# A change to a kernel

A Trainium2 kernel in raw Bass. Each change is traced through the code before it is run; then its result is given, and at the end why.

## The inputs

From the reference program:

~~~python
D_MODEL = 2048
BATCH = 1
SEQ = 256
DEPTH = 1
HEAD_DIM = 128
N_HEADS_A = 8
N_HEADS_B = 8
D_A = N_HEADS_A * HEAD_DIM
D_B = N_HEADS_B * HEAD_DIM
D_MIX = D_A + D_B
IDX_HEADS = 16
IDX_DIM = 64
DSA_TOPK_MAX = 256
MOBA_BLOCK = 256
MOBA_TOPK_MAX = 3
DSA_Q_CHUNK = 64
MOBA_Q_CHUNK = 16
RMS_EPS = 1e-6
NEG_INF = -1e30
COL_WIDTHS = [D_A, D_A, D_A, D_A,
              IDX_HEADS * IDX_DIM, IDX_DIM, IDX_HEADS,
              D_B, D_B, D_B, D_B]
D_IN = sum(COL_WIDTHS)
COL_SPLITS = [int(s) for s in np.cumsum(COL_WIDTHS)[:-1]]
D_MIX_2 = D_MODEL
RWKV_HEAD = 64
RWKV_WIDTH = D_MIX_2 // 2
RWKV_HEADS = RWKV_WIDTH // RWKV_HEAD
DECAY_LORA = 64
AAA_LORA = 64
GATE_LORA = 160
GN_EPS = 64e-5
QK_NOPE = 128
QK_ROPE = 64
V_HEAD = 128
MLA_WIDTH = D_MIX_2 - RWKV_WIDTH
MLA_HEADS = MLA_WIDTH // V_HEAD
Q_LORA = 512
KV_LORA = 512
ROPE_THETA = 10000.0
Q_BLOCK = 128
D_FF = 5632
CONV_W = 3
NORM_EPS = 1e-6
NEG_INF_2 = -1e30
D_IN_2 = sum(IN_SPLITS)
def setup_inputs(seed=0):
    out = dict(first_inputs(seed))
    for name, value in second_inputs(seed + 1).items():
        if name != "x":
            out[name + "_2"] = value
    return out
def setup_inputs(seed=0):
    import zlib
    import numpy as np
    out = dict(_drawn_inputs(seed))
    spreads = {}
    factors = {'b_ada': 5.589,
     'g_norm': 4.218,
     'q_norm_a': 8.0,
     'k_norm_a': 8.0,
     'k_norm_idx': 5.782,
     'q_norm_b': 8.0,
     'k_norm_b': 8.0,
     'rwkv_w2_2': 64.0,
     'rwkv_k_k_2': 27.481,
     'rwkv_gn_w_2': 16.184,
     'rwkv_gn_b_2': 45.61,
     'mla_q_norm_g_2': 8.0,
     'mla_kv_norm_g_2': 5.574,
     'ffn_conv_b_2': 27.61,
     'rwkv_k_a_2': 5.085,
     'rwkv_r_k_2': 3.729,
     'ffn_norm_g_2': 7.636}
    for name, (base, spread) in spreads.items():
        noise = np.random.default_rng([zlib.crc32(name.encode()), seed]).standard_normal(out[name].shape)
        drawn = base * np.exp(spread * noise) if base else spread * noise
        out[name] = jnp.asarray(drawn.astype(out[name].dtype))
    for name, factor in factors.items():
        out[name] = (out[name] * factor).astype(out[name].dtype)
    return out
~~~

## The kernel

This version passes the check below. Parts that the changes do not touch are left out, as marked.

~~~python
from contextlib import ExitStack
from itertools import islice
import numpy as np
import concourse.bass as bass
from concourse import mybir
F32 = mybir.dt.float32
F32R = mybir.dt.float32r
I32 = mybir.dt.int32
ALU = mybir.AluOpType
ACT = mybir.ActivationFunctionType
AX_X = mybir.AxisListType.X
ds = bass.ds
P = 128
L = 256
TT = L // P
D = 2048
# ... lines 17 to 19 left out
D_A = HEADS * DH
# ... lines 21 to 34 left out
N = 64
C = 64
NCH = L // C
# ... lines 38 to 47 left out
VEC = {}
# ... lines 49 to 59 left out
        row = 0
# ... lines 61 to 65 left out
class Chain:
    def __init__(self, eng, sem):
        self.eng, self.sem, self.n, self.i, self.per = eng, sem, 0, None, 0
    def value(self):
        return self.n if self.i is None else self.i * self.per + self.n
    def mark(self, ins):
        ins.then_inc(self.sem, 1)
        self.n += 1
        return ins
    def wait(self):
        self.eng.wait_ge(self.sem, self.value())
# ... lines 77 to 80 left out
        self.i, self.per, self.start = i, per, self.n
# ... lines 82 to 84 left out
class Steps:
    def __init__(self, sem, names):
        self.sem, self.names, self.at = sem, names, 0
    def mark(self, ins, name):
        assert self.names[self.at % len(self.names)] == name, (self.names[self.at % len(self.names)], name)
        self.at += 1
        ins.then_inc(self.sem, 1)
    def again(self, times, names):
        self.at += times * names
    def wait_turn(self, eng, name, step, i, per):
        eng.wait_ge(self.sem, i * per + (step * len(self.names) + (self.names.index(name) + 1)))
    def wait(self, eng, name, step):
        eng.wait_ge(self.sem, step * len(self.names) + (self.names.index(name) + 1))
def build(nc, a, out):
    ctx = ExitStack()
    with ctx:
# ... lines 101 to 104 left out
        BANK = [ctx.enter_context(nc.psum_tensor(f"bank{i}", [P, 512], F32)) for i in range(8)]
# ... lines 106 to 109 left out
        X = sb("X", 0, TT, D)
# ... lines 111 to 115 left out
        YR = sb("YR", 20480, 8, L)
# ... lines 117 to 129 left out
        def at(off, *shape):
            n = int(np.prod(shape))
            assert off + n <= ARENA, (off, n)
            v = arena[:, off:off + n]
            used[0] = off + n
            if len(shape) == 1:
                return v
            names = "abcd"[:len(shape)]
            return v.rearrange(f"p ({' '.join(names)}) -> p {' '.join(names)}",
                               **{m: s for m, s in zip(names[1:], shape[1:])})
        def col(name, j=0, n=1):
            g, row, _ = VEC[name]
# ... lines 142 to 160 left out
        Z1 = at(4096, 2, TT, D_A)
        QT = at(8192, 2, HEADS, L)
        KTT = at(12288, 2, HEADS, L)
# ... lines 164 to 198 left out
        RK = at(7168, 8, L)
        PT2 = at(24224, 2, SPAN)
        CQ = at(9472, 4, LORA)
        YM = at(9472, TT, 1024)
        KPE = at(11520, TT, ROPE)
        CT = at(11648, 8, L)
        QN = at(13696, HEADS, L)
        KN = at(15744, HEADS, L)
# ... lines 207 to 233 left out
        chunk_start = at(25252, L)
        YMT = at(7168, 8, L)
        heads4 = lambda v: v.rearrange("p (q n) -> p q n", q=4)
        heads4x2 = lambda v: v.rearrange("p (q two n) -> p q two n", q=4, two=2)
        LBr, AKr = ([[heads4x2(half1[:, 2048 * par + o + 512 * s_:2048 * par + o + 512 * (s_ + 1)]) for s_ in range(2)]
                     for par in range(2)] for o in (0, 1024))
        BKt = [[half1[:, 4096 + 512 * s_:4096 + 512 * (s_ + 1)] for s_ in range(2)], [at(21504 + 512 * s_, 512) for s_ in range(2)]]
# ... lines 241 to 247 stand in the diff
        low_block, fold_tmp = masks[:, 768:896].rearrange("p (two n) -> p two n", two=2), masks[:, 896:960]
        upto_diag, below = low_block[:, 0, :], low_block[:, 1, :]
        level0 = masks[:, 960:1024]
        I2 = masks[:, 1024:1088]
        head_ones = masks[:, 1088:1216]
        head_cols = head_ones.rearrange("p (h m) -> p h m", h=2)[:, :, 0]
        end_s = small[:, 264:296].rearrange("p (f c) -> p f c", c=NCH)
        mid_s = small[:, 296:328].rearrange("p (f c) -> p f c", c=NCH)
        fac = small[:, 328:360].rearrange("p (f c) -> p f c", c=NCH)
# ... lines 257 to 329 left out
        pe_step, act_step, dve_step = sem("pe_step"), sem("act_step"), sem("dve_step")
        pe_state, act_state, dve_state = sem("pe_state"), sem("act_state"), sem("dve_state")
        pe_new_state, act_tokens = sem("pe_new_state"), sem("act_tokens")
# ... lines 333 to 371 left out
        def attention_act(act, heads, base, S_sb, Pr, PTs, beside=lambda h: None):
# ... lines 373 to 380 left out
            def turn(h):
# ... lines 382 to 384 left out
                act.activation(PTs[:, h % 2, :], BANK[2 + h % 2][:, 0:SPAN], ACT.Copy).then_inc(probsT_taken, 1)
# ... lines 386 to 420 left out
        def load_params(eng, names):
            for name, _ in names:
# ... lines 423 to 496 left out
        def lows_before(n):
            split = [m for m in range(n) if not whole(m)]
            both = sum(shared(m) for m in split)
            return 2 * len(split) - both, both
        def low_part(eng, n, s, more, ready, fine=False):
            w = (s, width_of(n), tiles_of(n))
            eng.wait_ge(hi_ready, more * 2 + (2 * nth(n) + s + 1))
            lo, raw, hi = (half(*v, *w) for v in (low_of(n), raw_of(n), high_of(n)))
            for k in ((slice(0, 1), slice(1, 2)) if fine else (slice(0, 2),)):
                last = eng.tensor_tensor(lo[:, k, :], raw[:, k, :], hi[:, k, :], ALU.subtract)
            last.then_inc(ready, 1)
# ... lines 508 to 524 stand in the diff
        dve_state_names = both("Sum") + both("S")
        def view(tensor, at_slot, width, k=PK):
            return tensor[:, at_slot, :].rearrange("p (k n) -> p k n", k=k)[:, :, 0:width]
        def half(tensor, at_slot, s, width, k):
            return view(tensor, at_slot, width, k)[:, s * k // 2:(s + 1) * k // 2, :]
        @block.sync
        def _(sp):
            def load(n, src, width, k=PK, shift=0):
# ... lines 533 to 571 left out
            sp.dma_start(kin_g, a["k_norm_idx"][0:1, :].to_broadcast([P, IDX_DIM])).then_inc(params_in, 16)
# ... lines 573 to 580 left out
            with sp.Fori(2, 8) as j:
                chunk(n_br, w_in, j * CH, CH, shift=j * PIECES)
            with sp.Fori(0, 8) as j:
# ... lines 584 to 586 left out
            with sp.Fori(0, 4) as i:
# ... lines 588 to 592 left out
            with sp.Fori(0, 6) as i:
# ... lines 594 to 604 left out
            for m, (c, q) in enumerate(WO2_ORDER):
                if m == 1:
                    sp.wait_ge(probsT_ready, 3 * HEADS)
                elif m == 3:
# ... lines 609 to 611 left out
            with sp.Fori(0, FF // CH) as i:
# ... lines 613 to 621 left out
            with sp.Fori(1, FT // PK - 1) as i:
# ... lines 623 to 626 left out
            for n, (t, s) in enumerate(((0, 0), (0, 1), (1, 1))):
                sp.wait_ge(fin_ready, n + 1)
                o = slice(s * D // 2, (s + 1) * D // 2)
# ... lines 630 to 632 left out
        def _(pool):
# ... lines 634 to 655 left out
            def lows(first, end):
                with pool.Fori(0, (end - first) // PIECES) as i:
# ... lines 658 to 668 left out
            own.link(pool.memset(I2, 0.0))
            own.link(pool.memset(head_ones, 0.0))
            own.link(pool.affine_select(out=I2, in_=I2, compare_op=ALU.not_equal, fill=1.0, base=0,
                                        pattern=[[-1, N]], channel_multiplier=1))
            own.link(pool.affine_select(out=I2, in_=I2, compare_op=ALU.not_equal, fill=1.0, base=-N,
                                        pattern=[[-1, N]], channel_multiplier=1))
            for h in range(2):
                own.link(pool.memset(head_ones[h * N:(h + 1) * N, h * N:(h + 1) * N], 1.0))
            own.link(pool.memset(chunk_start, 1.0))
            pool.memset(chunk_start.rearrange("p (c t) -> p c t", t=C)[:, :, 0], 0.0).then_inc(rw_masks, 1)
            R_, K_, V_ = RKV[:, 0:8], RKV[:, 8:16], RKV[:, 16:24]
# ... lines 680 to 694 left out
            for f in range(8):
                ins = pool.tensor_scalar(RK[:, f, :], RK[:, f, :], col("rwkv_r_k_2", f), None, ALU.mult)
            ins.then_inc(rk_ready, 1)
# ... lines 698 to 700 left out
            def fold(dst, src):
                own.link(pool.tensor_tensor(dst, src[:, 0:N], src[:, N:2 * N], ALU.add))
            def half_blocks(dst, compare):
                own.link(pool.affine_select(out=block_tmp, in_=head_ones, compare_op=compare, fill=0.0, base=0,
                                            pattern=[[1, P]], channel_multiplier=-1))
                fold(dst, block_tmp)
            half_blocks(below, ALU.is_gt)
            half_blocks(upto_diag, ALU.is_ge)
            def level_mask(dst, b, odd):
# ... lines 710 to 714 left out
                                            pattern=[[-2 * b, nb], [0, b]], channel_multiplier=1))
                own.link(pool.affine_select(out=v, in_=v, compare_op=ALU.is_ge, fill=0.0, base=at_row + b - 1,
                                            pattern=[[2 * b, nb], [0, b]], channel_multiplier=-1))
                fold(dst, block_tmp)
            level_mask(level0, 1, 0)
            for m in range(LEVELS):
                level_mask(level[m], 1 << m, 1)
            pool.memset(small[:, 508:509], 0.0).then_inc(scan_masks, 1)
# ... lines 723 to 733 stand in the diff
                    D_.wait(pool, f"LB_{s}", c)
                    below_level(1, s, c)
                    if c >= 2:
                        S_.wait(pool, f"U_{s}", c - 2)
                    z = Zi[c % 2][s]
                    L_.mark(pool.tensor_tensor(z, LBr[c % 2][s][:, :, 1, :], level[0].unsqueeze(1).to_broadcast([P, 4, N]),
                                               ALU.mult), f"Zm_{s}")
                    L_.wait(pool, f"Zm_{s}", c)
                    L_.mark(pool.tensor_tensor(z, z, I2.unsqueeze(1).to_broadcast([P, 4, N]), ALU.add), f"Z0_{s}")
                for m in range(2, LEVELS):
# ... lines 744 to 746 left out
            for g in range(4):
                v = head_sel.rearrange("p (h m) -> p h m", h=2)
                own.link(pool.affine_select(out=v, in_=v, compare_op=ALU.not_equal, fill=1.0, base=-32 * g,
                                            pattern=[[-16, 2], [0, N]], channel_multiplier=1))
            pool.memset(small[:, 509:510], 0.0).then_inc(sel_set, 1)
            for g in range(4):
                k = slice(8 + 2 * g, 10 + 2 * g)
# ... lines 754 to 765 left out
        def _(pe):
            def highs(n, s, more=0):
                pe.wait_ge(hi_ready, more * 2 + (2 * nth(n) + s + 1))
            def split(n, k, more=0, pk=PK):
# ... lines 770 to 772 left out
                elif k % (pk // 2) == 0:
                    pe.wait_ge(lo_ready, more * (1 if shared(n) else 2) + (by_pool + k // (pk // 2) + 1))
            def done(k, last, pk=PK):
                if k == pk // 2 - 1:
                    last.then_inc(half_done, 1)
                elif k == pk - 1:
# ... lines 779 to 785 left out
            def high_product(out, hx, kk, t, w, start):
                o = slice(t * P, (t + 1) * P)
# ... lines 788 to 811 left out
            def feat_chunk(n, pair, width, more=0, begin=lambda kk: None, pk=PK):
                for q in range(KT // pk):
                    wh, wl = view(WH, nth(n + q) % 2, width, pk), view(WL, (n + q) % NSLOT, width, pk)
                    for k in range(pk):
# ... lines 816 to 818 left out
                        for f in range(width // P):
                            o = slice(f * P, (f + 1) * P)
# ... lines 821 to 845 left out
            def ada_piece(n, k, bank):
                arrived(n)
                for g in range(4):
                    o = slice(32 * g, 32 * g + 32)
                    last = pe.matmul(bank[o, :], CW[:, k, :], WR[:, n % NSLOT, g * CH:(g + 1) * CH], start=k == 0,
# ... lines 851 to 915 left out
            def to_feature(src, g, first, base, scaled=False):
                bank = BANK[first + (base + g) % 2]
# ... lines 918 to 1205 left out
            def sums_and_gates(h):
                if 2 <= h < 6:
                    bonus_sum(h - 2)
                elif h >= 6:
# ... lines 1210 to 1219 left out
            P_ = Steps(pe_step, pe_names)
            A_, D_, L_ = Steps(act_step, act_names), Steps(dve_step, dve_names), Steps(pool_step, pool_names)
            S_, AS_, DS_ = Steps(pe_state, pe_state_names), Steps(act_state, act_state_names), Steps(dve_state, dve_state_names)
            N_, B_ = Steps(pe_new_state, both("S")), Steps(act_tokens, both("BK"))
            halves = (slice(0, N), slice(N, P))
            swapped = halves[::-1]
            chunk_of = lambda v, c: v[:, :, c * C:(c + 1) * C]
            def each(s, bank, c0, width, *terms, swap=False, qs=range(4)):
                o = BANK[4 * s + bank][:, c0:c0 + 4 * width].rearrange("p (q n) -> p q n", q=4)
                for q in qs:
                    for n, (x, y) in enumerate(terms):
                        for h, to in zip(halves, swapped if swap else halves):
                            yield pe.matmul(o[to, q, :], x(h, q), y(h, q), start=(n == 0), stop=(n == len(terms) - 1))
            def four(*where, **how):
                for last in each(*where, **how):
                    pass
                return last
            def in_turn(one, other, ratio=1):
                other_last = None
                for last in one:
                    for other_last in islice(other, ratio):
                        pass
                for other_last in other:
                    pass
                return last, other_last
# ... lines 1245 to 1248 left out
            def of_pair(v):
                return lambda h, q: v[h, q, :]
            unit = lambda h, q: I2[h, :]
            def state_part(name, s, c, qs=range(4)):
                par = c % 2
                ak = lambda i: (lambda h, q: AKr[par][s][h, q, i, :])
                lb = lambda i: (lambda h, q: LBr[par][s][h, q, i, :])
                tok = lambda i: (lambda h, q: BKt[par][s][h, (4 * i + q) * N:(4 * i + q + 1) * N])
                r_, a_ = of_set(chunk_of(RA[:, 0], c), s), of_set(chunk_of(KKn, c), s)
                state, u, v = of_pair(ST[par][s]), of_pair(Us[s]), of_pair(Vp[par][s])
                if name == "P1":
                    return each(s, 2, 0, N, *([(a_, state)] if c else []), (ak(1), v), swap=True, qs=qs)
                if name == "U":
                    return each(s, 2, 4 * N, N, (of_pair(Zi[par][s]), of_pair(P1[s])), swap=True, qs=qs)
# ... lines 1263 to 1268 stand in the diff
                    if c >= 1:
                        DS_.wait(pe, f"S_{s}", c - 1)
                        AS_.wait(pe, f"Y_{s}", c - 1)
                    else:
# ... lines 1273 to 1279 stand in the diff
                    B_.wait(pe, f"BK_{s}", c + 1)
# ... lines 1281 to 1295 stand in the diff
                a_, b_, k_, v_ = (chunk_of(v, c) for v in (KKn, Bv, RKV[:, 8:16], RKV[:, 16:24]))
                for s in range(2):
                    lb = each(s, 0, 0, 2 * C, (of_set(b_, s), of_set_ra(c, s)))
                    if c == 0:
                        for last in lb:
                            pass
                    else:
                        state_wait("P1", s, c - 1)
                        last, p1_last = in_turn(lb, state_part("P1", s, c - 1), ratio=1 if c == 1 else 2)
                    P_.mark(last, f"LB_{s}")
                    if c >= 1:
# ... lines 1307 to 1313 stand in the diff
                    if c == 0:
                        for last in ak:
                            pass
                    else:
                        state_wait("U", s, c - 1)
                        last, u_last = in_turn(ak, state_part("U", s, c - 1))
                    P_.mark(last, f"AK_{s}")
                    if c >= 1:
                        S_.mark(u_last, f"U_{s}")
# ... lines 1323 to 1331 stand in the diff
                        for last in state_part("S", s, c - 1):
                            pass
                        N_.mark(last, f"S_{s}")
# ... lines 1335 to 1380 stand in the diff
                    for last in state_part(name, s, NCH - 1):
                        pass
                    S_.mark(last, f"{name}_{s}")
            for s in range(2):
                AS_.wait(pe, f"Y_{s}", NCH - 1)
            pe.wait_ge(g_copied, 4)
            for g in range(4):
# ... lines 1388 to 1394 left out
            def y_spread():
                pe.wait_ge(y_rstd_sq, 1)
                pe.wait_ge(sel_set, 1)
                for g in range(4):
                    o = slice(32 * g, 32 * g + 32)
# ... lines 1400 to 1454 left out
            with pe.Fori(1, FF // CH) as i:
                gate_up(i)
            def down(g, first, final, more=0):
                pe.wait_ge(a_ready, more + (g + 1))
                for c in range(4):
# ... lines 1460 to 1463 left out
                    for s in range(2):
                        ks = range(s * PK // 2, (s + 1) * PK // 2)
                        highs(n, s, more * PIECES)
                        for k in ks:
                            for t in range(TT):
                                o = slice(t * P, (t + 1) * P)
# ... lines 1470 to 1480 left out
            with pe.Fori(0, 4) as i:
# ... lines 1482 to 1485 left out
            for t in range(TT):
                o = slice(t * P, (t + 1) * P)
# ... lines 1488 to 1497 left out
        def _(act):
            own = Chain(act, act_chain_s)
            act.dma_start(c_rows[0:KT, :], a["c"][0].rearrange("(a n) -> a n", n=P)).then_inc(c_in, 16)
            for t in range(TT):
                act.dma_start(X[:, t, :], a["x"][0, t * P:(t + 1) * P, :]).then_inc(x_in, 16)
            def high(n, more=0, first=lambda s: None):
                for s in range(2):
# ... lines 1505 to 1515 left out
                    act.activation(half(WH, nth(n) % 2, *w), half(WR, n % NSLOT, *w), ACT.Copy).then_inc(hi_ready, 1)
# ... lines 1517 to 1521 left out
            def read_chunk(n, pair, dsts, func=ACT.Copy, more=0, width=CH, parts=P):
                act.wait_ge(piece_done, more + (n + PIECES))
                for t, dst in enumerate(dsts):
                    act.activation(dst, BANK[2 * pair + t][0:parts, 0:width], func).then_inc(act_took, 1)
# ... lines 1526 to 1530 left out
            for t in range(TT):
                act.activation(XN[t], X[:, t, :], ACT.Square, accum_out=ss[:, t:t + 1]).then_inc(ssq_ready, 1)
# ... lines 1533 to 1535 left out
            act.activation(XN[1], X[:, 1, :], ACT.Copy, scale=rstd[:, 1:2]).then_inc(xn_ready, 1)
            def take_in(g):
                act.wait_ge(xT_ready, g + 1)
                act.activation(xT[:, 2 * g:2 * g + 2, :].rearrange("p f n -> p (f n)"), BANK[TURN_BANK[g]][:, :],
                               ACT.Copy).then_inc(xT_taken, 2)
# ... lines 1541 to 1554 left out
            def take_split(hf, groups, base, ht, n, gains=None, biases=None):
                for g in range(groups):
# ... lines 1557 to 1561 left out
                    for f in range(2):
                        k = 2 * g + f
                        src = BANK[4 + (base + g) % 2][:, f * L:(f + 1) * L]
                        if biases:
                            ins = act.activation(hf[:, g % 2, f, :], src, ACT.Identity, bias=biases[k], scale=gains[k])
                        else:
                            ins = act.activation(hf[:, g % 2, f, :], src, ACT.Copy, scale=gains[k] if gains else 1.0)
                        ins.then_inc(xT_taken, 1)
                high(n + 3)
            for e in range(8):
# ... lines 1572 to 1575 left out
                act.activation(mod_row, BANK[0][:, :], ACT.Copy).then_inc(row_took, 1)
# ... lines 1577 to 1580 left out
                if e == 7:
                    act.wait_ge(piece_done, key_at(3) + 1)
                    act.activation(KIT, BANK[1][:, 0:L], ACT.Copy).then_inc(kiT_taken, 1)
# ... lines 1584 to 1589 left out
            def take_stage(i):
                act.wait_ge(half_done, nth(pair_at(7, i)) + 1)
                for t in range(TT):
                    act.activation(stage[:, i, t, :], BANK[2 + t][:, :], ACT.Copy).then_inc(act_took, 1)
            def take_queries(j):
                act.wait_ge(piece_done, pair_at(7, j) + 1)
                for t in range(TT):
                    act.activation(QI[:, 4 * j + 2 * t:4 * j + 2 * t + 2, :].rearrange("p a n -> p (a n)"),
                                   BANK[4 + 2 * j + t][:, :], ACT.Copy).then_inc(act_took, 1)
# ... lines 1599 to 1602 left out
            def take_heads(b, c):
                act.wait_ge(headT_ready, b * 4 + c + 1)
                dst = QT if c < 2 else KTT
# ... lines 1606 to 1611 left out
            for t in range(TT):
                act.activation(KI[:, t, :], BANK[0][:, t * P:t * P + KW], ACT.Copy).then_inc(act_took, 1)
# ... lines 1614 to 1623 left out
            act.activation(KB.rearrange("p a n -> p (a n)"), BANK[4][:, :], ACT.Copy).then_inc(kb_ready, 1)
# ... lines 1625 to 1661 left out
            act.dma_start(gate_row, a["b_ada"][0:1, 2 * D:3 * D].to_broadcast([P, D])).then_inc(bgate_in, 16)
            def take_y(g):
                act.wait_ge(xT_ready, 8 + g + 1)
                act.activation(HH[:, 2 * g:2 * g + 2, :].rearrange("p k n -> p (k n)"), y_bank(g)[:, :],
                               ACT.Copy).then_inc(xT_taken, 2)
            def gate_then_high(h):
                if h in Y_TURNS:
                    take_y(Y_TURNS.index(h))
                if h == 2 * HEADS - 1:
                    act.wait_ge(piece_done, n_gate + KT)
                    act.activation(gate_sum, BANK[0][:, :], ACT.Copy).then_inc(row_took, 1)
# ... lines 1673 to 1681 left out
            def squares(c, junk, base):
                for t in range(TT):
                    act.wait_ge(x_updated, base + 2 * c + t + 1)
                    act.activation(junk[:, t, c * CH:(c + 1) * CH], X[:, t, c * CH:(c + 1) * CH], ACT.Square,
# ... lines 1686 to 1711 left out
            for j in range(3):
                rest_then_next(n_c + PIECES * j)
                act.wait_ge(piece_done, n_c + PIECES * (j + 1))
                for t in range(TT):
                    for (b0, b1), which, (c0, c1) in C_PARTS[j]:
                        dst = KPE[:, t, :] if which == 2 else CQ[:, 2 * which + t, c0:c1]
                        ins = act.activation(dst, BANK[2 * (2, 1, 2)[j] + t][:, b0:b1], ACT.Copy, scale=rstd[:, t:t + 1])
                    ins.then_inc(act_took, 1)
# ... lines 1720 to 1734 left out
            def low_rank_out(r):
# ... lines 1736 to 1739 left out
                dst, bias = ((Lw, "rwkv_w0_2"), (Bv, "rwkv_a0_2"))[r // 4]
                for f in range(2):
                    k = 2 * (r % 4) + f
                    act.activation(dst[:, k, :], BANK[r][:, f * L:(f + 1) * L], ACT.Sigmoid,
# ... lines 1744 to 1752 left out
            for part in range(4):
                dst, o = (QN, KN)[part // 2], 4 * (part % 2)
                act.wait_ge(lora_ready, part + 1)
                for t in range(TT):
                    act.activation(dst[:, o + 2 * t:o + 2 * t + 2, :].rearrange("p a n -> p (a n)"), BANK[t][:, :],
                                   ACT.Copy, scale=scale if part < 2 else 1.0).then_inc(act_took, 1)
                act.wait_ge(piece_done, n_uq + 2 * (part + 1))
                for t in range(TT):
                    if part < 2:
                        act.activation(QPE[:, t, part * 256:(part + 1) * 256], BANK[2 + t][:, 0:256], ACT.Copy,
                                       scale=scale).then_inc(act_took, 1)
                    else:
                        act.activation(VM[:, t, (part - 2) * CH:(part - 1) * CH], BANK[2 + t][:, :],
                                       ACT.Copy).then_inc(act_took, 1)
# ... lines 1767 to 1769 left out
                elif part == 1:
# ... lines 1771 to 1774 left out
                elif part == 2:
# ... lines 1776 to 1782 left out
            def gate_out(g):
# ... lines 1784 to 1789 left out
                act.activation(G[:, 2 * g:2 * g + 2, :].rearrange("p f n -> p (f n)"), BANK[g % 2][:, :],
                               ACT.Copy).then_inc(g_copied, 1)
# ... lines 1792 to 1794 left out
            for g in range(4):
                act.wait_ge(xT_ready, 31 + g + 1)
                act.activation(YMT[:, 2 * g:2 * g + 2, :].rearrange("p f n -> p (f n)"), BANK[4 + (31 + g) % 2][:, :],
                               ACT.Copy).then_inc(xT_taken, 2)
            P_, A_ = Steps(pe_step, pe_names), Steps(act_step, act_names)
            S_, AS_ = Steps(pe_state, pe_state_names), Steps(act_state, act_state_names)
            B_ = Steps(act_tokens, both("BK"))
# ... lines 1802 to 1807 stand in the diff
                    dst = {"P1": P1[s], "U": Us[s], "Y": YR[:, 4 * s:4 * s + 4, c * C:(c + 1) * C]}[name]
                    S_.wait(act, f"{name}_{s}", c)
                    AS_.mark(act.activation(dst, heads4(BANK[4 * s + 2][:, c0:c0 + 4 * N]), ACT.Copy), f"{name}_{s}")
            flat4 = lambda v: v.rearrange("p q n -> p (q n)")
            for c in range(NCH):
# ... lines 1813 to 1821 stand in the diff
                            B_.mark(act.activation(BKt[c % 2][s], BANK[4 * s + 2][:, :], ACT.Copy), f"BK_{s}")
                if c >= 1:
                    take_state("Y", c - 1)
# ... lines 1825 to 1833 stand in the diff
                act.wait_ge(y_centred, g + 1)
                act.activation(YQ[:, 2 * g:2 * g + 2, :], YR[:, 2 * g:2 * g + 2, :], ACT.Square).then_inc(y_sq, 1)
            high(n_wo2 + 1)
            act.wait_ge(y_var, 1)
            sqrt_of(y_scale, y_scale).then_inc(y_rstd_sq, 1)
            high(n_wo2 + 2)
            for g in range(4):
# ... lines 1841 to 1859 left out
            act.dma_start(fg_row, a["final_norm_g_2"].rearrange("(o n) -> o n", o=1).to_broadcast([P, D])).then_inc(fg_in, 16)
# ... lines 1861 to 1868 left out
            with act.Fori(1, FF // CH) as i:
                gate_up(i)
            with act.Fori(0, FT // PK - 1) as i:
                rest_then_next(n_dn, i * PIECES)
            for n in (n_end - 2, n_end - 1):
                for s in range(2):
                    act.wait_ge(last_in, 32)
                    w = (s, CH, PK)
                    act.activation(half(*high_of(n), *w), half(*raw_of(n), *w), ACT.Copy).then_inc(hi_ready, 1)
            sqrt_of(small[:, 500:501], rstd[:, 0:1])
            for t in range(TT):
                for c in range(4):
                    act.wait_ge(x_updated, 16 + 4 * t + c + 1)
                    act.activation(XJ[:, t, c * CH:(c + 1) * CH], X[:, t, c * CH:(c + 1) * CH], ACT.Square,
# ... lines 1883 to 1887 left out
            act.activation(XN3[:, 1, 0:D // 2], XN3[:, 1, 0:D // 2], ACT.Copy, scale=rstd[:, 1:2]).then_inc(fin_act, 1)
# ... lines 1889 to 1891 left out
        def _(dve):
            own = Chain(dve, dve_chain_s)
            def inverse_mean(dst, src, width, eps=EPS):
                own.link(dve.tensor_scalar(dst, src, 1.0 / width, eps, ALU.mult, ALU.add))
                return dve.reciprocal(dst, dst)
# ... lines 1897 to 1907 left out
            def split_one(hf, g, base, first, hx=HX):
                k = slice(first + 2 * g, first + 2 * g + 2)
# ... lines 1910 to 1915 left out
            def spread_c(dst):
                dve.tensor_copy(dst, cs.unsqueeze(2).to_broadcast([P, KT, 32])).then_inc(c_wide, 1)
# ... lines 1918 to 1924 left out
            dve.tensor_scalar(XN[0], X[:, 0, :], rstd[:, 0:1], None, ALU.mult).then_inc(xn_ready, 1)
# ... lines 1926 to 1931 left out
            def columns(e):
                o = slice(2 * e, 2 * e + 2)
# ... lines 1934 to 1939 left out
            def scaled_split(g):
                k = slice(2 * g, 2 * g + 2)
# ... lines 1942 to 1948 left out
            def sum_up(e, c):
# ... lines 1950 to 1952 left out
                for t in range(TT):
                    if e == 0:
                        ins = dve.tensor_copy(qsum[:, c, t, :], BANK[2 + t][:, :])
                    else:
                        ins = dve.tensor_tensor(qsum[:, c, t, :], qsum[:, c, t, :], BANK[2 + t][:, :], ALU.add)
                    ins.then_inc(qsum_took, 1)
# ... lines 1959 to 1980 left out
            def choose_keys():
                for s in range(16):
# ... lines 1983 to 1986 left out
                    for f in range(2):
# ... lines 1988 to 1991 left out
                        else:
                            ins = dve.scalar_tensor_tensor(out=sc, in0=r, scalar=wt, in1=sc, op0=ALU.mult, op1=ALU.add)
                            if f == 1:
                                ins.then_inc(relu_used, 1)
# ... lines 1996 to 2116 left out
            gm, rm, _ = VEC["rwkv_mu_2"]
# ... lines 2118 to 2120 left out
            def add_halves(dst, bank, ready):
                dve.tensor_reduce(dst, BANK[bank][:, :].rearrange("p (h n) -> p n h", h=2), AX_X, ALU.add).then_inc(ready, 1)
# ... lines 2123 to 2134 left out
            def rotate(dst, src, t, heads, emit=None):
                sn = ang[:, 0, t, :].unsqueeze(1).to_broadcast([P, heads, 32])
                cn = ang[:, 1, t, :].unsqueeze(1).to_broadcast([P, heads, 32])
# ... lines 2138 to 2142 left out
                return (dve.tensor_tensor(dst[:, :, 0:32], tmp[0], tmp[1], ALU.subtract),
                        dve.tensor_tensor(dst[:, :, 32:64], tmp[2], tmp[3], ALU.add))
# ... lines 2145 to 2155 left out
            with dve.Fori(0, 3) as i:
# ... lines 2157 to 2170 left out
            R_, K_, V_ = RKV[:, 0:8], RKV[:, 8:16], RKV[:, 16:24]
# ... lines 2172 to 2174 left out
            for f in range(8):
                ins = dve.tensor_scalar(KKn[:, f, :], K_[:, f, :], col("rwkv_k_k_2", f), None, ALU.mult)
            ins.then_inc(kk_raw, 1)
# ... lines 2178 to 2186 left out
            own.link(dve.tensor_tensor(e4, e4, small[:, 296:328].unsqueeze(2).to_broadcast([P, 32, C]), ALU.subtract))
            own.link(dve.tensor_tensor(fac, end_s, mid_s, ALU.subtract))
            own.link(dve.tensor_tensor(fac[:, :, 0:NCH - 1], fac[:, :, 0:NCH - 1], mid_s[:, :, 1:NCH], ALU.add))
# ... lines 2190 to 2219 left out
            def decayed(h):
# ... lines 2221 to 2223 left out
                elif h == 4:
# ... lines 2225 to 2233 left out
            P_, D_ = Steps(pe_step, pe_names), Steps(dve_step, dve_names)
            N_, DS_ = Steps(pe_new_state, both("S")), Steps(dve_state, dve_state_names)
            four = lambda m: m.unsqueeze(1).to_broadcast([P, 4, N])
            blocks = low_block.unsqueeze(1).to_broadcast([P, 4, 2, N])
            bank4 = lambda s, b: heads4(BANK[4 * s + b][:, 0:4 * N])
            dve.wait_ge(scan_masks, 1)
            for c in range(NCH):
                par = c % 2
                for s in range(2):
                    P_.wait(dve, f"LB_{s}", c)
                    D_.mark(dve.tensor_tensor(LBr[par][s], heads4x2(BANK[4 * s][:, :]), blocks, ALU.mult), f"LB_{s}")
                for s in range(2):
                    P_.wait(dve, f"L_{s}", c)
                    D_.mark(dve.tensor_tensor(T2[s], bank4(s, 3), four(level0), ALU.mult), f"L_{s}")
                    D_.wait(dve, f"L_{s}", c)
                    D_.mark(dve.tensor_tensor(Xi[s], T2[s], four(I2), ALU.add), f"X0_{s}")
# ... lines 2250 to 2274 stand in the diff
                dve.wait_ge(y_sum, g + 1)
                dve.scalar_tensor_tensor(out=two(YR, g), in0=BANK[g][:, :], scalar=-1.0 / N, in1=two(YR, g),
                                         op0=ALU.mult, op1=ALU.add).then_inc(y_centred, 1)
            dve.wait_ge(y_sum, 5)
            own.link(dve.tensor_scalar(y_scale, BANK[0][:, :], 1.0 / N, GN_EPS, ALU.mult, ALU.add))
            dve.reciprocal(y_scale, y_scale).then_inc(y_var, 1)
            dve.wait_ge(bonus_took, 4)
# ... lines 2282 to 2287 left out
            for g in range(4):
                dve.wait_ge(y_scaled, 2 * (g + 1))
                own.link(dve.tensor_tensor(two(YR, g), two(YR, g), two(BV, g), ALU.add))
                k = slice(2 * g, 2 * g + 2)
# ... lines 2292 to 2294 left out
            for c in range(4):
                dve.wait_ge(piece_done, n_wo2 + WO2_END[c])
                for t in range(TT):
                    xc = X[:, t, c * CH:(c + 1) * CH]
# ... lines 2299 to 2351 left out
            with dve.Fori(0, FF // CH - 1) as i:
# ... lines 2353 to 2360 left out
            with dve.Fori(0, 4) as i:
# ... lines 2362 to 2371 left out
            def last_x(t, c):
                dve.wait_ge(last_done, 4 * t + c + 1)
                xc = X[:, t, c * CH:(c + 1) * CH]
# ... lines 2375 to 2379 left out
            def last_scale(t, s):
                o = slice(s * D // 2, (s + 1) * D // 2)
                dve.scalar_tensor_tensor(out=XN3[:, t, o], in0=X[:, t, o], scalar=rstd[:, t:t + 1], in1=fg_row[:, o],
# ... lines 2383 to 2393 left out
            dve.tensor_tensor(XN3[:, 1, 0:D // 2], X[:, 1, 0:D // 2], fg_row[:, 0:D // 2], ALU.mult).then_inc(fin_gained, 1)
# ... lines 2395 to 2418 left out
~~~

## The check

Each version is built for the chip and then run in the instruction-level simulator with its race detector on. The run must end, and the outputs must be finite and agree with the reference within bounds. A version can fail by a data race, a semaphore race, a deadlock, NaN or inf, wrong values, a read of memory that it has not written, or a refusal by the build. The simulator fills memory that was never written with NaN and refuses most reads of bytes that still belong to an earlier tile.

## Change 1, to the kernel above

~~~diff
--- before.py
+++ after.py
@@ -241,7 +241,7 @@
         Zi = [[at(22528 + 512 * par + 256 * s_, 4, N) for s_ in range(2)] for par in range(2)]
         Vp = [[at(15360 + 512 * par + 256 * s_, 4, N) for s_ in range(2)] for par in range(2)]
         Xi, T2, P1, Us = ([at(16384 + 512 * i + 256 * s_, 4, N) for s_ in range(2)] for i in range(4))
-        LM = [[at(18432 + 1280 * s_ + 256 * i, 4, N) for i in range(3)] for s_ in range(2)]
+        LM = [[at(18432 + 1280 * s_ + 256 * i, 4, N) for i in range(2)] for s_ in range(2)]
         ST = [[at(o + 256 * s_, 4, N) for s_ in range(2)] for o in (20992, 19200)]
         level = [masks[:, N * i:N * (i + 1)] for i in range(6)]
         block_tmp = level0T
@@ -508,17 +508,16 @@
         LEVELS = 6
         def both(*names):
             return [f"{n}_{s}" for s in range(2) for n in names]
-        def xz_names(m):
-            return [f"{w}{m}_{s}" for s in range(2) for w in ("XZ" if m < LEVELS - 1 else "Z")]
+        def quarters(*names, of=range(4)):
+            return [f"{n}_{g}" for g in of for n in names]
         levels_pe, levels_dve, levels_act = [], [], []
-        for m in range(1, LEVELS):
-            if m >= 2:
-                levels_pe += both(f"T{m}") + (both("V") if m == LEVELS - 1 else []) + xz_names(m)
-            levels_dve += both(f"T{m}") + both(f"Z{m}")
-            levels_act += both(f"X{m}" if m < LEVELS - 1 else "V")
-        pe_names = both("LB") + both("L") + both("AK") + both("T1") + xz_names(1) + both("BK") + levels_pe
-        act_names = levels_act
-        dve_names = both("LB") + both("L", "X0") + both("AK") + levels_dve
+        for m in range(2, LEVELS):
+            levels_pe += quarters(f"T{m}") + quarters(f"X{m}", f"Z{m}")
+            levels_dve += quarters(f"T{m}") + quarters(f"Z{m}", of=(0, 1))
+            levels_act += (quarters(f"X{m}") if m < LEVELS - 1 else []) + quarters(f"Z{m}", of=(2, 3))
+        pe_names = both("LB") + both("L") + both("AK") + both("T1") + both("X1", "Z1") + both("BK") + levels_pe + both("V")
+        act_names = quarters("X1") + quarters("Z1", of=(2, 3)) + levels_act + both("V")
+        dve_names = both("LB") + both("L", "X0") + both("AK") + both("T1") + quarters("Z1", of=(0, 1)) + levels_dve
         pool_names = both("M1", "Zm", "Z0") + both("M2") + both("M3") + both("M4") + both("M5")
         pe_state_names = both("P1") + both("U") + both("Y")
         act_state_names = both("P1") + both("U") + both("Y")
@@ -723,11 +722,11 @@
             P_, S_ = Steps(pe_step, pe_names), Steps(pe_state, pe_state_names)
             D_, L_ = Steps(dve_step, dve_names), Steps(pool_step, pool_names)
             def below_level(m, s, c):
-                if m in (3, 4):
-                    P_.wait(pool, f"T{m - 1}_{s}", c)
-                elif c >= 1:
-                    P_.wait(pool, f"T{4 if m == 2 else m}_{s}", c - 1)
-                L_.mark(pool.tensor_tensor(LM[s][min(m - 1, 1) if m < 5 else 2], LBr[c % 2][s][:, :, 1, :],
+                if m == 1 and c >= 1:
+                    P_.wait(pool, f"T1_{s}", c - 1)
+                elif m >= 3 or (m == 2 and c >= 1):
+                    P_.wait(pool, f"T{m - 1 if m >= 3 else LEVELS - 1}_{2 * s + 1}", c if m >= 3 else c - 1)
+                L_.mark(pool.tensor_tensor(LM[s][min(m - 1, 1)], LBr[c % 2][s][:, :, 1, :],
                                            level[m].unsqueeze(1).to_broadcast([P, 4, N]), ALU.mult), f"M{m}_{s}")
             for c in range(NCH):
                 for s in range(2):
@@ -1263,6 +1262,8 @@
                 if name == "Y":
                     return each(s, 2, 0, N, *([(state, r_)] if c else []), (u, lb(0)), (v, ak(0)), qs=qs)
                 return each(s, 2, 0, N, (tok(0), u), (tok(1), v), qs=qs)
+            def taken_z(g, c):
+                (D_, A_)[g // 2].wait(pe, f"Z{LEVELS - 1}_{g}", c)
             def state_wait(name, s, c):
                 if name == "P1":
                     A_.wait(pe, f"V_{s}", c)
@@ -1273,7 +1274,8 @@
                         B_.wait(pe, f"BK_{s}", c)
                 elif name == "U":
                     AS_.wait(pe, f"P1_{s}", c)
-                    D_.wait(pe, f"Z{LEVELS - 1}_{s}", c)
+                    taken_z(2 * s, c)
+                    taken_z(2 * s + 1, c)
                 elif name == "S":
                     AS_.wait(pe, f"U_{s}", c)
                 elif c < NCH - 1:
@@ -1281,15 +1283,21 @@
                 else:
                     AS_.wait(pe, f"U_{s}", c)
             def level_t(m, s):
-                return each(s, 3, 0, N, (of_pair(LM[s][min(m - 1, 1) if m < 5 else 2]), of_pair(Xi[s])), swap=m > 1)
-            def level_xz(m, s, c):
+                j, g = (0, s) if m == 1 else (1, s % 2)
+                set_, bank, qs = (s, 3, range(4)) if m == 1 else (s // 2, (3, 1)[g], range(2 * g, 2 * g + 2))
+                return four(set_, bank, 0, N, (of_pair(LM[set_][j]), of_pair(Xi[set_])), swap=m > 1, qs=qs)
+            def first_xz(s, c):
                 z, t2 = of_pair(Zi[c % 2][s]), of_pair(T2[s])
-                if m < LEVELS - 1:
-                    x_last, z_last = in_turn(each(s, 0, 0, N, (z, t2), swap=m > 1), each(s, 1, 0, N, (t2, z), swap=m == 1))
-                    P_.mark(x_last, f"X{m}_{s}")
-                    P_.mark(z_last, f"Z{m}_{s}")
-                else:
-                    P_.mark(four(s, 1, 0, N, (t2, z)), f"Z{m}_{s}")
+                x_last, z_last = in_turn(each(s, 0, 0, N, (z, t2)), each(s, 1, 0, N, (t2, z), swap=True))
+                P_.mark(x_last, f"X1_{s}")
+                P_.mark(z_last, f"Z1_{s}")
+            def level_xz(g, c):
+                s, qs = g // 2, range(2 * (g % 2), 2 * (g % 2) + 2)
+                z, t2 = of_pair(Zi[c % 2][s]), of_pair(T2[s])
+                x_last, z_last = in_turn(each(s, (0, 2)[g % 2], 0, N, (z, t2), swap=True, qs=qs),
+                                         each(s, (3, 1)[g % 2], 0, N, (t2, z), qs=qs))
+                P_.mark(x_last, f"X2_{g}")
+                P_.mark(z_last, f"Z2_{g}")
             pe.wait_ge(ops_ready, 5)
             pe.wait_ge(scan_masks, 1)
             for c in range(NCH):
@@ -1307,7 +1315,7 @@
                         S_.mark(p1_last, f"P1_{s}")
                 for s in range(2):
                     if c >= 1:
-                        D_.wait(pe, f"T{LEVELS - 1}_{s}", c - 1)
+                        taken_z(2 * s, c - 1)
                     P_.mark(four(s, 3, 0, C, (of_set(a_, s), of_set(b_, s))), f"L_{s}")
                 for s in range(2):
                     ak = each(s, 1, 0, 2 * C, (of_set(k_, s), of_set_ra(c, s)))
@@ -1323,9 +1331,7 @@
                 for s in range(2):
                     L_.wait(pe, f"M1_{s}", c)
                     D_.wait(pe, f"X0_{s}", c)
-                    for last in level_t(1, s):
-                        pass
-                    P_.mark(last, f"T1_{s}")
+                    P_.mark(level_t(1, s), f"T1_{s}")
                 if c >= 1:
                     for s in range(2):
                         state_wait("S", s, c - 1)
@@ -1335,46 +1341,36 @@
                 for s in range(2):
                     L_.wait(pe, f"Z0_{s}", c)
                     D_.wait(pe, f"T1_{s}", c)
-                    level_xz(1, s, c)
+                    first_xz(s, c)
                 for s in range(2):
                     if c >= 1:
                         DS_.wait(pe, f"Sum_{s}", c - 1)
                     four(s, 2, 0, N, (of_set(b_, s), unit))
                     P_.mark(four(s, 2, 4 * N, N, (of_set(k_, s), unit)), f"BK_{s}")
-                with pe.Fori(0, LEVELS - 3) as i:
-                    for s in range(2):
-                        L_.wait_turn(pe, f"M2_{s}", c, i, 2)
-                        A_.wait_turn(pe, f"X1_{s}", c, i, 2)
+                for s in range(2):
+                    B_.wait(pe, f"BK_{s}", c)
+                with pe.Fori(0, LEVELS - 2) as i:
+                    for g in range(4):
+                        if g % 2 == 0:
+                            L_.wait_turn(pe, f"M2_{g // 2}", c, i, 2)
+                        (D_, A_)[g // 2].wait_turn(pe, f"Z1_{g}", c, i, 6)
+                        A_.wait_turn(pe, f"X1_{g}", c, i, 6)
                         pe.sem_inc(level_begun, 1)
-                        for last in level_t(2, s):
-                            pass
-                        P_.mark(last, f"T2_{s}")
-                    for s in range(2):
-                        D_.wait_turn(pe, f"T2_{s}", c, i, 4)
+                        P_.mark(level_t(2, g), f"T2_{g}")
+                    for g in range(4):
+                        D_.wait_turn(pe, f"T2_{g}", c, i, 6)
                         pe.sem_inc(level_begun, 1)
-                        level_xz(2, s, c)
-                P_.again(LEVELS - 4, 6)
-                for s in range(2):
-                    L_.wait(pe, f"M{LEVELS - 1}_{s}", c)
-                    A_.wait(pe, f"X{LEVELS - 2}_{s}", c)
-                    t = level_t(LEVELS - 1, s)
-                    if c == 0:
-                        for last in t:
-                            pass
-                    else:
-                        state_wait("Y", s, c - 1)
-                        last, _ = in_turn(t, state_part("Y", s, c - 1, range(2)))
-                    P_.mark(last, f"T{LEVELS - 1}_{s}")
+                        level_xz(g, c)
+                P_.again(LEVELS - 3, 12)
                 if c >= 1:
                     for s in range(2):
-                        for last in state_part("Y", s, c - 1, range(2, 4)):
+                        state_wait("Y", s, c - 1)
+                        for last in state_part("Y", s, c - 1):
                             pass
                         S_.mark(last, f"Y_{s}")
                 for s in range(2):
+                    taken_z(2 * s + 1, c)
                     P_.mark(four(s, 0, 0, N, (of_set(v_, s), unit)), f"V_{s}")
-                for s in range(2):
-                    D_.wait(pe, f"T{LEVELS - 1}_{s}", c)
-                    level_xz(LEVELS - 1, s, c)
             for name in ("P1", "U", "Y"):
                 for s in range(2):
                     state_wait(name, s, NCH - 1)
@@ -1802,6 +1798,11 @@
             def take(name, s, c, bank, c0, dst):
                 P_.wait(act, f"{name}_{s}", c)
                 A_.mark(act.activation(dst, BANK[4 * s + bank][:, c0:c0 + dst.shape[1]], ACT.Copy), f"{name}_{s}")
+            def take_quarter(name, m, g, c, dst):
+                s, h = g // 2, slice(2 * (g % 2), 2 * (g % 2) + 2)
+                bank = {"X": 0, "Z": 1}[name] if m == 1 else {"X": (0, 2), "Z": (3, 1)}[name][g % 2]
+                P_.wait(act, f"{name}{m}_{s if m == 1 else g}", c)
+                A_.mark(act.activation(dst[:, h, :], heads4(BANK[4 * s + bank][:, 0:4 * N])[:, h, :], ACT.Copy), f"{name}{m}_{g}")
             def take_state(name, c):
                 for s in range(2):
                     c0 = 4 * N if name == "U" else 0
@@ -1813,9 +1814,12 @@
                 if c >= 1:
                     take_state("P1", c - 1)
                     take_state("U", c - 1)
-                for m in range(1, LEVELS - 1):
-                    for s in range(2):
-                        take(f"X{m}", s, c, 0, 0, flat4(Xi[s]))
+                for m in range(1, LEVELS):
+                    if m < LEVELS - 1:
+                        for g in range(4):
+                            take_quarter("X", m, g, c, Xi[g // 2])
+                    for g in (2, 3):
+                        take_quarter("Z", m, g, c, Zi[c % 2][1])
                     if m == 1:
                         for s in range(2):
                             P_.wait(act, f"BK_{s}", c)
@@ -1825,9 +1829,9 @@
                 for s in range(2):
                     take("V", s, c, 0, 0, flat4(Vp[c % 2][s]))
             take_state("P1", NCH - 1)
+            take_state("U", NCH - 1)
             for g in range(4):
                 act.activation(HH[:, 8 + 2 * g:10 + 2 * g, :], YMT[:, 2 * g:2 * g + 2, :], ACT.Copy).then_inc(y_hi, 1)
-            take_state("U", NCH - 1)
             take_state("Y", NCH - 1)
             high(n_wo2)
             for g in range(4):
@@ -2250,25 +2254,35 @@
                 for s in range(2):
                     P_.wait(dve, f"AK_{s}", c)
                     D_.mark(dve.tensor_tensor(AKr[par][s], heads4x2(BANK[4 * s + 1][:, :]), blocks, ALU.mult), f"AK_{s}")
-                for m in range(1, LEVELS):
+                for s in range(2):
+                    P_.wait(dve, f"T1_{s}", c)
+                    D_.mark(dve.tensor_tensor(T2[s], bank4(s, 3), four(I2), ALU.add), f"T1_{s}")
+                if c >= 1:
+                    new, old = ST[c % 2], ST[(c - 1) % 2]
                     for s in range(2):
-                        P_.wait(dve, f"T{m}_{s}", c)
-                        D_.mark(dve.tensor_tensor(T2[s], bank4(s, 3), four(I2), ALU.add), f"T{m}_{s}")
-                    if m == 1 and c >= 1:
-                        new, old = ST[c % 2], ST[(c - 1) % 2]
-                        for s in range(2):
-                            N_.wait(dve, f"S_{s}", c - 1)
-                            ins = (dve.tensor_copy(new[s], bank4(s, 2)) if c == 1 else
-                                   dve.tensor_tensor(new[s], bank4(s, 2), old[s], ALU.add))
-                            DS_.mark(ins, f"Sum_{s}")
+                        N_.wait(dve, f"S_{s}", c - 1)
+                        ins = (dve.tensor_copy(new[s], bank4(s, 2)) if c == 1 else
+                               dve.tensor_tensor(new[s], bank4(s, 2), old[s], ALU.add))
+                        DS_.mark(ins, f"Sum_{s}")
+                P_.wait(dve, "Z1_0", c)
+                for g in range(2):
+                    h = slice(2 * g, 2 * g + 2)
+                    D_.mark(dve.tensor_copy(Zi[par][0][:, h, :], bank4(0, 1)[:, h, :]), f"Z1_{g}")
+                if c >= 1:
                     for s in range(2):
-                        P_.wait(dve, f"Z{m}_{s}", c)
-                        D_.mark(dve.tensor_copy(Zi[par][s], bank4(s, 1)), f"Z{m}_{s}")
-                    if m == 1 and c >= 1:
-                        for s in range(2):
-                            DS_.wait(dve, f"Sum_{s}", c - 1)
-                            DS_.mark(dve.tensor_tensor(new[s], new[s], fac[:, 4 * s:4 * s + 4, c - 1:c].to_broadcast([P, 4, N]),
-                                                       ALU.mult), f"S_{s}")
+                        DS_.wait(dve, f"Sum_{s}", c - 1)
+                        DS_.mark(dve.tensor_tensor(new[s], new[s], fac[:, 4 * s:4 * s + 4, c - 1:c].to_broadcast([P, 4, N]),
+                                                   ALU.mult), f"S_{s}")
+                for m in range(2, LEVELS):
+                    for g in range(4):
+                        s, h = g // 2, slice(2 * (g % 2), 2 * (g % 2) + 2)
+                        P_.wait(dve, f"T{m}_{g}", c)
+                        D_.mark(dve.tensor_tensor(T2[s][:, h, :], bank4(s, (3, 1)[g % 2])[:, h, :],
+                                                  I2.unsqueeze(1).to_broadcast([P, 2, N]), ALU.add), f"T{m}_{g}")
+                    for g in range(2):
+                        h = slice(2 * g, 2 * g + 2)
+                        P_.wait(dve, f"Z{m}_{g}", c)
+                        D_.mark(dve.tensor_copy(Zi[par][0][:, h, :], bank4(0, (3, 1)[g])[:, h, :]), f"Z{m}_{g}")
             def two(v, g):
                 return fl(v[:, 2 * g:2 * g + 2, :])
             for g in range(4):
~~~

### Trace

1. Hunks in order.
- `LM` shrinks from 3 to 2 buffers per set; offsets 18432+1280s+256i stay.
- Name lists: levels 2..5 go by quarters g=0..3; per chunk pe_names, act_names and dve_names are rebuilt.
- Pool `below_level`: levels 2..5 all write `LM[s][1]`; waits on `pe_step` change.
- PE: `taken_z` added; `state_wait("U")` and `L_s` use it; `level_t` for m>1 and `level_xz` use banks 3/1 (T, Z) and 0/2 (X) by g%2, while `first_xz` keeps banks 0 and 1; the loop runs 4 trips; a wait on `BK_s` precedes it; Y and V follow it.
- ACT: `take_quarter` copies X quarters and Z quarters 2, 3 into `Xi`, `Zi[c%2][1]`; `take_state("U")` moves up.
- DVE: T and Z copies by quarter; Z only for g=0, 1.

2. Counts. PE marks per trip: T2_0..3, then X2_g, Z2_g for four g: 12. The body is traced once (12 marks) and `again(3, 12)` adds 36: 48, equal to 4 levels × 12 in `levels_pe`. At m=5 `level_xz` marks X too, and `quarters(f"X{m}", f"Z{m}")` lists it. DVE: 8 names (LB, L/X0, AK), T1 at 9–10, Z1_0 11, Z1_1 12, then 6 per level: T2_0..3 13–16, Z2_0 17, Z2_1 18; total 36. ACT: X1_0..3 1–4, Z1_2 5, Z1_3 6, six each for m=2..4 (up to 24), Z5_2 25, Z5_3 26, V 27–28. The emission order on each engine follows these lists, so the asserts hold.

3. `wait_turn` with stride 6. DVE Z1_0=11: i=0 → 11, i=1 → 17 (Z2_0), i=3 → 29 (Z4_0). ACT X1_0=1: 1, 7, 19 (X4_0). ACT Z1_2=5: 5, 11, 23 (Z4_2). DVE T2_0=13: i=3 → 31 (T5_0). Pool M2_s stride 2: i=3 reaches M5_s. Every value names the intended mark.

4. Bank readers at level 1, c=0. `first_xz(0)` writes banks 0 and 1, `first_xz(1)` banks 4 and 5. ACT reads bank 0 (X1_0, X1_1), bank 4, then bank 5 (Z1_2, Z1_3); DVE reads bank 1 (Z1_0, Z1_1). The Trainium skill's page "PSUM — Partial Sum Buffer" says two engines on one bank and quadrant collide even at disjoint columns. So the next PE write into each bank needs all its readers done. T2_0 writes bank 3, last read by DVE T1_0, before Z1_0. T2_1 writes bank 1 after Z1_1 (12), which also covers 11. T2_2 writes bank 7, read by T1_1, covered by 11. T2_3 writes bank 5 after ACT Z1_3. `level_xz(0)` writes bank 0 after ACT X1_1, waited at g=1.

5. Middle trip i=1 (m=3). T3_0 into bank 3 waits Z2_0, the DVE read of bank 3. T3_1 into bank 1 waits Z2_1; T3_2 into bank 7 waits ACT Z2_2; T3_3 into bank 5 waits Z2_3. X3_0 into bank 0 follows ACT X2_0, X3_1 into bank 2 follows X2_1. Z3_g overwrites the bank of T3_g after `D_.wait_turn(pe, f"T2_{g}"...)`. DVE reads bank 7 for T3_2 while ACT's last read of it, Z2_2, was waited by PE before T3_2; ACT reads it again only after PE Z3_2, which follows DVE T3_2. No two engines share a bank at once.

6. SBUF quarters. ACT writes `Xi` quarter g after PE X{m}_g, later than T{m}_g that read it; the PSUM page says matmuls complete in program order, so a mark on a later matmul covers earlier ones. Z{m}_g is issued interleaved after X (`in_turn`, z last), so the `Zi` write waits for both readers of z. DVE rewrites `T2` quarter g after T{m}_g, later than the previous X/Z that read it. At m=1 ACT waits `X1_{s}`, `Z1_{s}` with s=g//2=1 for g=2, 3, names present in `both("X1", "Z1")`.

7. Bank 2 and 6, newly written by X of odd g. BK is written there before the loop; ACT reads it at BK_s, and `B_.wait(pe, f"BK_{s}", c)` now holds PE until that read is done. After the loop X5_1 lands in bank 2, unread; Y(c−1) follows and overwrites with `start=(n == 0)`. ACT's last read X4_1 was waited at i=3. P1 of the next chunk waits `Y_s`, or for c=0 BK. ACT order: X1, Z1, BK, levels 2–5, Y, V; PE emits BK before it waits for it, so no cycle forms.

8. After the last trip. V_s writes bank 4s after unread X5_{2s}; ACT X4 reads are waited. `taken_z(2s+1, c)` before V_s: DVE Z5_1=36 needs PE Z5_1, emitted; ACT Z5_3=26 precedes Y and V on ACT. It frees banks 1 and 5 for `ak` of c+1. `L_s` of c+1 writes bank 3 or 7 after `taken_z(2s, c)`, the Z5_0 and Z5_2 reads. LB_s of c+1 into bank 4s: for s with `state_wait("P1")` ahead of it, `V_s` is waited, since `lb` is a generator run inside `in_turn`. U reads `Zi` after both quarters are taken.

9. Pool and `LM[s][1]`. M3_s waits T2_{2s+1}, covering T2_{2s}; M5_s waits T4_{2s+1}; M2_s of c≥1 waits T5_{2s+1} of c−1; M1 waits T1_s of c−1. PE waits M only at even g, and g+1 reads the same buffer in the same trip. Cycle test: trip i=1, g=0 needs M3_0, which needs T2_1 and M2_1, both from trip 0. The lines of the pool loop over m (744–746) are left out; they use pool names that did not change. `Zi[c%2][1]` is now written by ACT: pool's Zm at c waits U(c−2) on PE, which waited Z5_3; ACT Z1_2 follows PE Z1_1, after `Z0_1`. `LBr` reuse at c+2 is ordered through PE waits on M5. `ST[1]` at 19200 lies clear of `LM` (18432–18944, 19712–20224).

10. Values. Old `level_t` for m>1 swapped halves; the new `swap=m > 1` does the same, with `LM[set_][1]` holding level m. X uses `swap=True`, Z no swap, as before for m>1; `first_xz` keeps X unswapped and Z swapped. Columns: `each` writes `o[to, q, :]` for q in 2–3 at columns 128–256, and the readers take `[:, h, :]` of the same four-way view. The T2_1 `start` clears written-bits in bank 1 only after its last group is complete. Operands: one PSUM input per DVE op, the broadcast `[P, 2, N]` matches the slice, ACT reads PSUM and writes SBUF float32.

11. Row tiles. Halves 0–63 and 64–127 write different quadrants of one bank, with or without swap, so the PSUM page's row-tile collision needs the same quadrant. T (swapped) and Z (unswapped) now share bank 3, separated by the DVE T read. X5 (swapped) then V or Y (unswapped) hit one bank from opposite row tiles: V has semaphore waits on Z5 takes, which follow the X5 matmuls. Y(c−1) into bank 6 after X5_3: only Z5_3's final matmul and all of Y_0 lie between; into bank 2, `level_xz(2)` and `(3)` lie between. For c<NCH−1 `state_wait("Y")` gives only the BK wait, so these rest on program-order completion of matmuls.

12. Tail. Moving `take_state("U", 3)` above the `HH` copies: U needs PE U, which needs P1 taken and Z5, all earlier; the copies wait on nothing printed. `level_begun` now gets more increments; no wait on it is printed.

13. Weighing. Counts, bank hand-overs, pool reuse and values all close. The riskiest new access is X of odd g into banks 2 and 6, closed by `B_.wait(pe, f"BK_{s}", c)` on one side; the swapped X5 followed by unswapped Y in bank 6 remains a lesser possible race. The forecast is a pass.

Verdict before the run: it passes the check (chance of passing: 77 in 100).

### Result

The version failed with a data race.

~~~text
PsumBankConflict: PSUM bank conflict (core 0): PE WRITE(bank2) and the earlier PE WRITE(bank2) both use PSUM bank 2, partitions 0-31, and nothing orders them: the earlier instruction is PE instruction #5044 and engine PE is only synchronized with PE instructions through #5029. PSUM collision: two Tensor Engine matmuls from different row tiles (stationary operands at SBUF partitions 64 and 0, tiling mode 64x64) write the same PSUM bank quadrant (partitions 0-63 and 0-63) without ordering. The PE array runs different row tiles of one tiling mode concurrently; on trn2 this is NRT error 1004 (PSUM_COLLISION) at 4 or more fp32 columns per matmul and silently wrong sums at 1-2 columns.
Prior Instruction I-6920 :  PE Matmult out=[dt.float32@bank2_set+192:[[512, 64], [1, 64]]] in=[dt.float32@arena_61_set+1655488:[[25600, 64], [1, 64]], dt.float32@arena_61_set+1661632:[[25600, 64], [1, 64]]] start_tensor_calc=True stop_tensor_calc=True tile_size=(64, 64) tile_position=(64, 0)  update:S[pe_step]++1
Current Instruction I-6949 :  PE Matmult wait:S[act_tokens]>=3 out=[dt.float32@bank2_set:[[512, 64], [1, 64]]] in=[dt.float32@half1_64_set:[[5120, 64], [1, 64]], dt.float32@arena_61_set+17920:[[25600, 64], [1, 64]]] start_tensor_calc=True stop_tensor_calc=False tile_size=(64, 64) tile_position=(0, 0) 
~~~

## Trying a fix

Step 11 holds the fault: I-6920 is `X5_1`, row tile 64, column 192 of bank 2; I-6949, waiting `act_tokens` >= 3 (`BK_0` of chunk 1), opens `Y_0`, row tile 0. Program order does not separate row tiles. Y needs Z5 takes first; bank 6 likewise.

~~~diff
--- before.py
+++ after.py
@@ -1365,4 +1365,5 @@
                 if c >= 1:
                     for s in range(2):
+                        taken_z(2 * s + 1, c)
                         state_wait("Y", s, c - 1)
                         for last in state_part("Y", s, c - 1):
~~~

`Z5_1` and `Z5_3` are marked on matmuls issued after the last of `X5_1` and `X5_3`, so their takes by DVE and ACT order both X5 writes before Y in banks 2 and 6. DVE takes `Z5_1` without needing Y, and ACT takes `Z5_3` before `take_state("Y", c - 1)`, so no cycle forms. No count or space changes. A later fault hidden by this one, in the pool reuse or the tail, is the remaining risk. Chance of passing: 86 in 100.

The patched version passed the check.

The run confirms that Y behind the Z5 takes passes, in banks 2 and 6; the patched version was not run on a chip. It cures the fault. The wait asks slightly more than the completion of X5: for c >= 1, PE holds Y until DVE or ACT has copied `Z5_{2s+1}`, so Y loses its overlap with that copy. The later `taken_z(2 * s + 1, c)` before V is then already met, and stays needed at c=0.

## Why change 1 failed

The Trainium skill's page "PSUM — Partial Sum Buffer" gives the rule: different row tiles may not write one bank quadrant at the same time, and software must synchronise them. Before the change X never wrote bank 2 or 6, and Y there came after the unswapped BK, behind the BK wait. Whether the 17 matmuls in between keep the pair apart on a chip was not run.

The trace in hindsight. Step 11 named the pair, "X5 (swapped) then V or Y (unswapped) hit one bank from opposite row tiles", saw that Y had only the BK wait, and closed with "these rest on program-order completion of matmuls". In-order completion lets a later mark cover earlier matmuls; it does not order two writers that run concurrently in different row tiles. Listing PE's waits between X5_1 and Y would have shown that none depends on the X5_1 mark: the T5_2, T5_3 and BK_0 waits are for takes of PE results issued before it, while V had `taken_z(2 * s + 1, c)`.

Step 7's "Y(c−1) follows and overwrites with `start=(n == 0)`" settled values, not ordering. Step 11 omitted Z5_1's final matmul from those in between. Step 13 said the bank hand-overs all close, which is false for X5 to Y in banks 2 and 6. It called the gap a "lesser possible race" and put it in bank 6; the wait is missing in both banks, and bank 2 (s=0) comes first. The counts of steps 2 and 3 recount correctly.

To carry over. When a change gives a PSUM bank a new matmul writer, above all one whose result nobody reads, compare its row tile with those of the matmuls before and after it in the same bank quadrant. Where the row tiles differ in one tiling mode, the later matmul must sit behind a semaphore wait that follows the earlier write's completion, or behind an explicit drain. Swapped halves are one way in which they come to differ. Program order on TensorE does not supply that ordering.
